# A change to a kernel

A Trainium2 kernel in Tile for eight cores. Each change is traced through the code before it is run; then its result is given, and at the end why.

## The inputs

From the reference program:

~~~python
D_MODEL = 1024
BATCH = 1
SEQ = 1024
DEPTH = 1
SB_HEADS = 8
SB_HEAD_DIM = 64
SB_WIDTH = SB_HEADS * SB_HEAD_DIM
Q_BLOCK = 128
HG_HEADS = 4
HG_KEY_DIM = 128
HG_VAL_DIM = 128
HG_KEY_WIDTH = HG_HEADS * HG_KEY_DIM
HG_WIDTH = HG_HEADS * HG_VAL_DIM
HG_CHUNK = 64
MIX_WIDTH = SB_WIDTH + HG_WIDTH
FFN_HIDDEN = -(-8 * D_MODEL // (3 * 256)) * 256
IN_SIZES = (SB_WIDTH, SB_WIDTH, SB_WIDTH, HG_KEY_WIDTH, HG_KEY_WIDTH,
            HG_WIDTH, HG_WIDTH, D_MODEL, D_MODEL)
IN_WIDTH = sum(IN_SIZES)
EPS = 1e-6
kernel_name = "stickbreaking_hgrn2_gated_hybrid_block"
_drawn_inputs = setup_float32
def setup_float32(seed: int = 0) -> dict:
    key = jax.random.key(0)
    ks = jax.random.split(key, 13)
    n = jax.random.normal
    f32 = jnp.float32
    return {
        "x": n(ks[0], (BATCH, SEQ, D_MODEL), f32),
        "norm1_g": 1.0 + 0.02 * n(ks[1], (DEPTH, D_MODEL), f32),
        "w_in": n(ks[2], (DEPTH, D_MODEL, IN_WIDTH), f32) * D_MODEL ** -0.5,
        "q_norm_g": 1.0 + 0.02 * n(ks[3], (DEPTH, SB_HEAD_DIM), f32),
        "k_norm_g": 1.0 + 0.02 * n(ks[4], (DEPTH, SB_HEAD_DIM), f32),
        "lb_table": 0.5 * n(ks[5], (DEPTH + 1, HG_KEY_WIDTH), f32),
        "hg_norm_g": 1.0 + 0.02 * n(ks[6], (DEPTH, HG_VAL_DIM), f32),
        "w_branch": n(ks[7], (DEPTH, MIX_WIDTH, D_MODEL), f32) * SB_WIDTH ** -0.5,
        "w_out": n(ks[8], (DEPTH, D_MODEL, D_MODEL), f32) * D_MODEL ** -0.5,
        "norm2_g": 1.0 + 0.02 * n(ks[9], (DEPTH, D_MODEL), f32),
        "w_ffn_gate": n(ks[10], (DEPTH, D_MODEL, FFN_HIDDEN), f32) * D_MODEL ** -0.5,
        "w_ffn_up": n(ks[11], (DEPTH, D_MODEL, FFN_HIDDEN), f32) * D_MODEL ** -0.5,
        "w_ffn_down": n(ks[12], (DEPTH, FFN_HIDDEN, D_MODEL), f32) * FFN_HIDDEN ** -0.5,
    }
def setup_float32(seed=0):
    import zlib
    import numpy as np
    out = dict(_drawn_inputs(seed))
    spreads = {}
    factors = {'norm1_g': 3.997,
     'q_norm_g': 23.23,
     'k_norm_g': 32.13,
     'lb_table': 2.899,
     'hg_norm_g': 8.0,
     'norm2_g': 12.999}
    for name, (base, spread) in spreads.items():
        noise = np.random.default_rng([zlib.crc32(name.encode()), seed]).standard_normal(out[name].shape)
        drawn = base * np.exp(spread * noise) if base else spread * noise
        out[name] = __import__('jax').numpy.asarray(drawn.astype(out[name].dtype))
    for name, factor in factors.items():
        out[name] = (out[name] * factor).astype(out[name].dtype)
    return out
def setup_inputs():
    return {k: jnp.asarray(v).astype(jnp.bfloat16) for k, v in setup_float32(0).items()}
~~~

## The kernel

This version passes the check below.

~~~python
import numpy as np
from contextlib import ExitStack
import concourse.bass as bass
import concourse.tile as tile
from concourse import mybir
F32 = mybir.dt.float32
F16 = mybir.dt.float16
BF = mybir.dt.bfloat16
U8 = mybir.dt.uint8
AF = mybir.ActivationFunctionType
OP = mybir.AluOpType
AX = mybir.AxisListType
G8 = [list(range(8))]
EPS = 1e-6
HID = 2816
def input_shard_spec():
    return {}
def _consts():
    i = np.arange(128)
    ident = np.eye(128, dtype=np.float16)
    lstrict = (i[:, None] > i[None, :]).astype(np.float16)
    ones = np.ones((128, 128), np.float16)
    f16 = np.stack([ident, lstrict, ones], axis=1)
    masks = []
    for lv in range(8):
        if lv == 0:
            m = i[:, None] == i[None, :]
        else:
            c = 1 << (lv - 1)
            same = (i[:, None] // (2 * c)) == (i[None, :] // (2 * c))
            m = same & ((i[:, None] // c) % 2 == 0) & ((i[None, :] // c) % 2 == 1)
        masks.append(m)
    u8 = np.stack(masks, axis=1).astype(np.uint8)
    return f16, u8
def kernel(tc, ins, outs):
    nc = tc.nc
    out = outs[0]
    V, S, P, T, D = nc.vector, nc.scalar, nc.gpsimd, nc.tensor, nc.sync
    pid = D.partition_id()
    h = pid // 2
    cf16, cu8 = _consts()
    cf_d = nc.inline_tensor(cf16, name="c_f16")
    cu_d = nc.inline_tensor(cu8, name="c_u8")
    par = np.arange(8) % 2
    par_d = nc.inline_tensor(np.stack([1 - par, par], axis=1).astype(np.float32), name="c_par")
    vh4 = (V.partition_id() % 2) * 4
    vbase = (vh4, 4 - vh4)
    tpid = T.partition_id()
    tslot = (tpid // 2) * 2
    spid = S.partition_id()
    ppid = P.partition_id()
    sh4 = (spid % 2) * 4
    sbase = (sh4, 4 - sh4)
    dh = (pid % 2) * 512
    dbase = (dh, 512 - dh)
    x_in = ins["x"][0]
    w_in = ins["w_in"][0].rearrange("(k p) n -> p k n", p=128)
    w_br = ins["w_branch"][0].rearrange("(k p) n -> p k n", p=128)
    w_o = ins["w_out"][0].rearrange("(k p) n -> p k n", p=128)
    w_g = ins["w_ffn_gate"][0].rearrange("(k p) n -> p k n", p=128)
    w_u = ins["w_ffn_up"][0].rearrange("(k p) n -> p k n", p=128)
    w_d = ins["w_ffn_down"][0].rearrange("(k p) n -> p k n", p=128)
    NPRE = 3
    with ExitStack() as top:
        pp = top.enter_context(tc.sbuf_pool(name="persist", bufs=1))
        ps = top.enter_context(tc.psum_pool(name="ps", bufs=1))
        def mm(shape=(128, 512), dt=F32):
            return ps.tile(list(shape), dt, name="mm", tag="mm", bufs=3)
        def hgp(shape=(128, 4, 128), dt=F32):
            return ps.tile(list(shape), dt, name="hgp", tag="hgp", bufs=2)
        def tp(shape, dt):
            return ps.tile(list(shape), dt, name="tp", tag="tp", bufs=1)
        def acc(shape):
            return ps.tile(list(shape), F32, name="acc", tag="acc", bufs=2)
        cf = pp.tile([128, 3, 128], F16, name="cf")
        cm = pp.tile([128, 8, 128], U8, name="cm")
        ident, lstrict, ones = cf[:, 0, :], cf[:, 1, :], cf[:, 2, :]
        identb = pp.tile([128, 128], BF, name="identb")
        nhalf = pp.tile([128, 16], F32, name="nhalf")
        V.memset(nhalf[:], -0.5)
        wz = pp.tile([128, 512], BF, name="wz")
        V.memset(wz[:], 0.0)
        wt = pp.tile([128, 16], F32, name="wt")
        S.activation(wt[:], nhalf[:], AF.Tanh)
        wp = acc([128, 512])
        T.matmul(wp[:, 0:128], lhsT=wz[:, 0:128], rhs=wz[:, bass.ds(tslot, 128)], start=True, stop=True)
        V.memset(wt[:, bass.ds(vh4, 1)], 0.0)
        for i in range(14):
            T.matmul(wp[:], lhsT=wz[:, 0:128], rhs=wz[:], start=True, stop=True)
        xown = pp.tile([128, 1024], BF, name="xown")
        wbr = pp.tile([128, 8, 1024], BF, name="wbr")
        wo = pp.tile([128, 8, 1024], BF, name="wo")
        osend = pp.tile([128, 8, 64], BF, name="osend")
        orecv = pp.tile([128, 8, 64], BF, name="orecv")
        xs = pp.tile([128, 8, 3, 128], F16, name="xs")
        xr = pp.tile([128, 8, 3, 128], F16, name="xr")
        Es = pp.tile([128, 128], BF, name="Es")
        Er = pp.tile([128, 8, 128], BF, name="Er")
        msk = pp.tile([128, 2], F32, name="msk")
        scr = pp.tile([1, 128], BF, name="scr")
        vecs = pp.tile([128, 24], BF, name="vecs")
        vecf = pp.tile([128, 32], F32, name="vecf")
        ngb = pp.tile([128, 128], BF, name="ngb")
        wgt = [pp.tile([128, 8, 512], BF, name=f"wgt{c}", tag=f"wgt{c}") for c in range(NPRE)]
        wup = [pp.tile([128, 8, 512], BF, name=f"wup{c}", tag=f"wup{c}") for c in range(NPRE)]
        def rms_pow(dst, ssq, n, width):
            V.tensor_scalar(dst, ssq, 1.0 / n, EPS, op0=OP.mult, op1=OP.add)
            return P.tensor_tensor(out=dst, in0=dst, in1=nhalf[:, 0:width], op=OP.pow)
        with tc.sbuf_pool(name="early", bufs=1) as pe, tc.sbuf_pool(name="ph1", bufs=1) as p1, tc.sbuf_pool(name="work", bufs=2) as wk, ExitStack() as ph1x:
            wtok = pe.tile([128, 8, 192], BF, name="wtok")
            wqf = pe.tile([128, 8, 256], BF, name="wqf")
            wig = pe.tile([128, 8, 256], BF, name="wig")
            wgs = pe.tile([128, 8, 256], BF, name="wgs")
            xr_ = [p1.tile([128, 8, 512], BF, name=f"xr{hf}", tag=f"xr{hf}") for hf in range(2)]
            S.dma_start(out=vecs[:, 0:8], in_=ins["norm1_g"][0].rearrange("(k p) -> p k", p=128))
            S.dma_start(out=wqf[:, :, 128:256], in_=w_in[:, :, bass.ds(2048 + (spid // 2) * 128, 128)])
            S.dma_start(out=cf[:], in_=cf_d[:])
            for r in range(2):
                P.dma_start(out=vecs[:, 19 + r:20 + r], in_=ins["lb_table"][r, bass.ds((ppid // 2) * 128, 128)].rearrange("(p o) -> p o", o=1))
            for hf in range(2):
                P.dma_start(out=vecs[64 * hf:64 * hf + 64, 16:17], in_=ins["q_norm_g"][0].rearrange("(p o) -> p o", o=1))
                P.dma_start(out=vecs[64 * hf:64 * hf + 64, 17:18], in_=ins["k_norm_g"][0].rearrange("(p o) -> p o", o=1))
            def ldx(sl):
                for kq in range(2):
                    D.dma_start(out=xr_[sl][:, 4 * kq:4 * kq + 4, :], in_=x_in[bass.ds(dbase[sl], 512), kq * 512:kq * 512 + 512], transpose=True)
            ldx(0)
            D.dma_start(out=wqf[:, :, 0:128], in_=w_in[:, :, bass.ds(1536 + h * 128, 128)])
            for j, base in enumerate((0, 512, 1024)):
                D.dma_start(out=wtok[:, :, j * 64:(j + 1) * 64], in_=w_in[:, :, bass.ds(base + pid * 64, 64)])
            ldx(1)
            D.dma_start(out=cm[:], in_=cu_d[:])
            D.dma_start(out=msk[:], in_=par_d[bass.ds(pid, 1), :].to_broadcast([128, 2]))
            for j, base in enumerate((2560, 3072)):
                D.dma_start(out=wig[:, :, j * 128:(j + 1) * 128], in_=w_in[:, :, bass.ds(base + h * 128, 128)])
            for j, base in enumerate((3584, 4608)):
                D.dma_start(out=wgs[:, :, j * 128:(j + 1) * 128], in_=w_in[:, :, bass.ds(base + pid * 128, 128)])
            D.dma_start(out=ngb[:], in_=ins["hg_norm_g"][0:1, :].to_broadcast([128, 128]))
            D.dma_start(out=vecs[:, 8:16], in_=ins["norm2_g"][0].rearrange("(k p) -> p k", p=128))
            D.dma_start(out=xown[:], in_=x_in[bass.ds(pid * 128, 128), :])
            bulk = []
            for dst, src in [(wbr, w_br), (wo, w_o)]:
                bulk += [(dst[:, 2 * i:2 * i + 2], src[:, 2 * i:2 * i + 2]) for i in range(4)]
            for c in range(NPRE):
                for dst, src in ((wgt[c], w_g), (wup[c], w_u)):
                    bulk += [(dst[:, 4 * i:4 * i + 4], src[:, 4 * i:4 * i + 4, 512 * c:512 * c + 512]) for i in range(2)]
            ticks = []
            def issue(pieces):
                for dst, src in pieces:
                    if len(done) < 3:
                        D.dma_start(out=dst, in_=src)
                    else:
                        tick = D.dma_start(out=scr[0:1, 2 * len(done):2 * len(done) + 2], in_=done[-2][0:1, 0, 0:2])
                        ticks.append(tick)
                        if len(ticks) > 1:
                            with tc.issue_after(ticks[-2].ins):
                                D.dma_start(out=dst, in_=src)
                        else:
                            D.dma_start(out=dst, in_=src)
                    done.append(dst)
            done = []
            issue(bulk)
            g1, g2 = vecf[:, 0:8], vecf[:, 8:16]
            V.tensor_copy(g1, vecs[:, 0:8])
            xT = pp.tile([128, 2, 8, 512], BF, name="xT", tag="xT")
            rstd = p1.tile([128, 8], F32, name="rstd")
            rb = pe.tile([128, 2, 512], F32, name="rb")
            pw_ = []
            dgl = []
            csl = []
            prl = []
            fql = []
            def xprep(hf):
                for k in range(8):
                    with (tc.issue_after(dgl[0].ins) if hf else ExitStack()):
                        V.tensor_scalar(xT[:, hf, k, :], xr_[hf][:, k, :], g1[:, k:k + 1], None, op0=OP.mult)
            def stats(hf):
                sq = pe.tile([128, 8, 512], BF, name="sq", tag="sq")
                for q in range(4):
                    xs_ = xr_[hf][:, 2 * q:2 * q + 2, :]
                    if q % 2 == 0 or (hf == 1 and q == 1):
                        S.activation(sq[:, 2 * q:2 * q + 2, :], xs_, AF.Square)
                    else:
                        with (tc.issue_after(dgl[0].ins) if hf else ExitStack()):
                            V.tensor_tensor(out=sq[:, 2 * q:2 * q + 2, :], in0=xs_, in1=xs_, op=OP.mult)
                pss = tp((128, 512), F32)
                for k in range(8):
                    if hf == 0:
                        for _ in range(5 if k == 4 else 1):
                            T.matmul(wp[:], lhsT=wz[:, 0:128], rhs=wz[:], start=True, stop=True)
                    for b in range(4):
                        cs = T.matmul(pss[:, b:b + 1], lhsT=sq[:, k, b * 128:(b + 1) * 128], rhs=ones[:, 0:1],
                                      start=b == 0 and k == 0, stop=b == 3 and k == 7)
                csl.append(cs)
                pw_.append(rms_pow(rstd[:, 4 * hf:4 * hf + 4], pss[:, 0:4], 1024, 4))
                dg = pe.tile([128, 4, 128], F16, name="dg", tag="dg")
                for b in range(4):
                    d = V.tensor_scalar(dg[:, b, :], ident, rstd[:, 4 * hf + b:4 * hf + b + 1], None, op0=OP.mult)
                dgl.append(d)
                prb = tp((128, 512), F32)
                pr = T.matmul(prb[:], lhsT=ones, rhs=dg[:].rearrange("p b f -> p (b f)"), start=True, stop=True)
                prl.append(pr)
                S.activation(rb[:, hf, :], prb[:], AF.Copy)
            omlb = vecf[:, 22:24]
            gqk = vecf[:, 21:22]
            def lbprep():
                V.tensor_copy(vecf[:, 19:21], vecs[:, 19:21])
                lt = vecf[:, 24:25]
                V.tensor_tensor(out=lt, in0=vecf[:, 20:21], in1=vecf[:, 19:20], op=OP.subtract)
                S.activation(lt, lt, AF.Tanh, scale=0.5)
                V.tensor_scalar(vecf[:, 22:23], lt, 0.25, 0.25, op0=OP.mult, op1=OP.add)
                V.tensor_scalar(vecf[:, 23:24], vecf[:, 22:23], -1.0, None, op0=OP.mult)
                V.tensor_scalar(vecf[:, 25:26], vecf[:, 22:23], -1.0, 1.0, op0=OP.mult, op1=OP.add)
            fT = p1.tile([128, 512], F32, name="fT")
            Kd = p1.tile([128, 512], F16, name="Kd")
            Qd = p1.tile([128, 512], F16, name="Qd")
            ig = p1.tile([128, 4, 256], F16, name="ig")
            last_th = []
            def fq():
                hl, nhl, omh = vecf[:, 22:23], vecf[:, 23:24], vecf[:, 25:26]
                pf = mm()
                for k in range(8):
                    with (tc.issue_after(csl[0].ins) if k > 3 else ExitStack()):
                        pfm = T.matmul(pf[:], lhsT=wqf[:, k, 128:256], rhs=xT[:, 0, k, :], start=k == 0, stop=k == 7)
                pq = mm()
                for k in range(8):
                    with tc.issue_after((prl[0] if k > 3 else csl[0]).ins):
                        pqm = T.matmul(pq[:], lhsT=wqf[:, k, 0:128], rhs=xT[:, 0, k, :], start=k == 0, stop=k == 7)
                fql.append(pqm)
                fin = pe.tile([128, 512], F32, name="fin", tag="fin")
                qsg = pe.tile([128, 512], F32, name="qsg", tag="qsg")
                qraw = pe.tile([128, 512], F32, name="qraw", tag="qraw")
                rbo = rb[:, 0, :]
                V.tensor_tensor(out=fin[:], in0=pf[:], in1=rbo, op=OP.mult)
                S.activation(fin[:], fin[:], AF.Tanh, scale=0.5)
                V.tensor_tensor(out=qraw[:], in0=pq[:], in1=rbo, op=OP.mult)
                last_th.append(S.activation(qsg[:], qraw[:], AF.Tanh, scale=0.5))
                S.activation(Kd[:], fin[:], AF.Identity, scale=nhl, bias=hl)
                V.scalar_tensor_tensor(Qd[:], qsg[:], 1.0, qraw[:], op0=OP.add, op1=OP.mult)
                V.tensor_scalar(fT[:], fin[:], hl, omh, op0=OP.mult, op1=OP.add)
            def igproj():
                for jj in range(2):
                    pt = acc((128, 2, 256))
                    for j in range(2):
                        for k in range(8):
                            T.matmul(pt[:, j, :], lhsT=xT[:, 0, k, (2 * jj + j) * 128:(2 * jj + j) * 128 + 128], rhs=wig[:, k, :],
                                     start=k == 0, stop=k == 7)
                    for j in range(2):
                        S.activation(ig[:, 2 * jj + j, :], pt[:, j, :], AF.Copy, scale=rstd[:, 2 * jj + j:2 * jj + j + 1])
            def gates(hf):
                for j in range(2):
                    pg = acc((128, 512))
                    for k in range(8):
                        T.matmul(pg[:], lhsT=wgs[:, k, j * 128:(j + 1) * 128], rhs=xT[:, hf, k, :], start=k == 0, stop=k == 7)
                    V.tensor_tensor(out=xs[:, bass.ds(vbase[hf], 4), j, :], in0=pg[:].rearrange("p (s f) -> p s f", s=4), in1=rb[:, hf, :].rearrange("p (s f) -> p s f", s=4), op=OP.mult)
            At = p1.tile([128, 4, 128], BF, name="At")
            Tt = [fT[:]]
            def levels(hooks):
                for lv in range(8):
                    if lv in hooks:
                        hooks[lv]()
                    K3, Q3 = Kd[:], Qd[:]
                    if lv == 1:
                        V.tensor_tensor(out=Q3, in0=Q3, in1=Tt[0], op=OP.mult)
                    pa = hgp()
                    for j in range(4):
                        T.matmul(pa[:, j, :], lhsT=K3[:, j * 128:(j + 1) * 128], rhs=Q3[:, j * 128:(j + 1) * 128],
                                 start=True, stop=True)
                    if lv > 0:
                        c = 1 << (lv - 1)
                        m = 512 // (2 * c)
                        Kv = K3.rearrange("p (m two c) -> p m two c", two=2, c=c)
                        Qv = Q3.rearrange("p (m two c) -> p m two c", two=2, c=c)
                        Tv = Tt[0].rearrange("p (m two) -> p m two", two=2)
                        V.tensor_tensor(out=Qv[:, :, 1, :], in0=Qv[:, :, 1, :],
                                        in1=Tv[:, :, 0].unsqueeze(2).to_broadcast([128, m, c]), op=OP.mult)
                        P.tensor_tensor(out=Kv[:, :, 0, :], in0=Kv[:, :, 0, :],
                                        in1=Tv[:, :, 1].unsqueeze(2).to_broadcast([128, m, c]), op=OP.mult)
                        nT = p1.tile([128, m], F32, name=f"T_{lv}")
                        P.tensor_tensor(out=nT[:], in0=Tv[:, :, 0], in1=Tv[:, :, 1], op=OP.mult)
                        Tt[0] = nT[:]
                    mb = cm[:, lv, :].unsqueeze(1).to_broadcast([128, 4, 128])
                    if lv == 0:
                        V.tensor_tensor(out=At[:], in0=pa[:], in1=mb, op=OP.mult)
                    elif lv == 7:
                        S.activation(At[0:64, :, 64:128], pa[0:64, :, 64:128], AF.Copy)
                    elif lv == 6:
                        for i in range(2):
                            S.activation(At[64 * i:64 * i + 32, :, 64 * i + 32:64 * i + 64], pa[64 * i:64 * i + 32, :, 64 * i + 32:64 * i + 64], AF.Copy)
                    else:
                        V.copy_predicated(At[:], mb, pa[:])
            vq = p1.tile([128, 8, 192], F16, name="vq")
            qn = pe.tile([128, 8, 64], F16, name="qn")
            kn = pe.tile([128, 8, 64], F16, name="kn")
            qT = p1.tile([64, 1024], F16, name="qT")
            kT = p1.tile([64, 1024], F16, name="kT")
            rq = p1.tile([128, 8], F32, name="rq")
            rk = p1.tile([128, 8], F32, name="rk")
            def tokmm(hf):
                for b in range(4 * hf, 4 * hf + 4):
                    pt = hgp((128, 192)) if b == 3 else mm((128, 192))
                    for k in range(8):
                      with tc.issue_after(fql[0].ins):
                        T.matmul(pt[:], lhsT=xT[:, hf, k, (b % 4) * 128:(b % 4) * 128 + 128], rhs=wtok[:, k, :],
                                 start=k == 0, stop=k == 7)
                    S.activation(vq[:, bass.ds(sbase[hf] + b % 4, 1), :].rearrange("p o f -> p (o f)"), pt[:], AF.Copy, scale=rstd[:, b:b + 1])
            def toknorm(hf):
                bsl = slice(4 * hf, 4 * hf + 4)
                bs = slice(hf * 512, hf * 512 + 512)
                j2 = pe.tile([128, 4, 128], BF, name="j2", bufs=2)
                ss2 = pe.tile([128, 8], F32, name="ss2", bufs=2)
                t = tp([64, 2, 4, 128], F16)
                S.activation(j2[:], vq[:, bsl, 0:128], AF.Square)
                V.tensor_reduce(out=ss2[:].rearrange("p (a b) -> p b a", a=2), in_=j2[:].rearrange("p b (a f) -> p b a f", a=2), op=OP.add, axis=AX.X)
                rms_pow(rk[:, bsl], ss2[:, 4:8], 64, 4)
                rms_pow(rq[:, bsl], ss2[:, 0:4], 64, 4)
                V.tensor_tensor(out=kn[:, bsl, :], in0=vq[:, bsl, 64:128], in1=rk[:, bsl].unsqueeze(2).to_broadcast([128, 4, 64]), op=OP.mult)
                t = tp([64, 2, 4, 128], F16)
                for i in range(4):
                    T.transpose(t[:, 1, i, :], kn[:, 4 * hf + i, :], ident)
                S.activation(kT[:, bs], t[:, 1].rearrange("p a b -> p (a b)"), AF.Copy)
                V.tensor_tensor(out=qn[:, bsl, :], in0=vq[:, bsl, 0:64], in1=rq[:, bsl].unsqueeze(2).to_broadcast([128, 4, 64]), op=OP.mult)
                for i in range(4):
                    T.transpose(t[:, 0, i, :], qn[:, 4 * hf + i, :], ident)
                V.tensor_scalar(qT[:, bs], t[:, 0].rearrange("p a b -> p (a b)"), gqk[0:64], None, op0=OP.mult)
            sp, nl = {}, {}
            last_sp = [None]
            spa = [p1.tile([128, 4096], BF, name=f"spa{b}", tag=f"xr{b}") for b in range(2)] + [p1.tile([128, 1024], BF, name="spc")]
            spb = [spa[b // 4][:, b % 4 * 1024:b % 4 * 1024 + 1024] for b in range(9)]
            place = {}
            for (H, i), (b, o, n) in {(0, 0): (0, 0, 512), (0, 1): (1, 0, 384), (0, 3): (1, 768, 128), (0, 2): (2, 0, 256),
                                      (1, 6): (2, 512, 256), (1, 5): (3, 0, 384), (1, 7): (3, 768, 128), (1, 4): (4, 0, 512),
                                      (1, 3): (5, 0, 512), (1, 2): (6, 0, 512), (1, 1): (7, 0, 512), (1, 0): (8, 0, 512)}.items():
                place[H, i] = (spb[b][:, o:o + n], spb[b][:, o + n:o + 2 * n])
            def scores(H):
                for i in range(4 * H + 3, -1, -1):
                    t0 = max(512 * H, 128 * i)
                    n = 512 * H + 512 - t0
                    z = mm()
                    T.matmul(z[:, 0:n], lhsT=kT[:, i * 128:(i + 1) * 128], rhs=qT[:, t0:t0 + n],
                             start=True, stop=True)
                    sp[H, i], nl[H, i] = place[H, i]
                    with tc.issue_after(last_th[-1].ins):
                        S.activation(sp[H, i][:], z[:, 0:n], AF.Softplus)
                    last_sp[0] = S.activation(nl[H, i][:], z[:, 0:n], AF.Softplus, scale=-1.0)
                    if t0 == 128 * i:
                        P.affine_select(out=sp[H, i][:, 0:128], in_=sp[H, i][:, 0:128], pattern=[[1, 128]],
                                        compare_op=OP.is_gt, fill=0.0, base=0, channel_multiplier=-1)
                        P.affine_select(out=nl[H, i][:, 0:128], in_=nl[H, i][:, 0:128], pattern=[[1, 128]],
                                        compare_op=OP.is_gt, fill=30000.0, base=0, channel_multiplier=-1)
            stats(0)
            xprep(0)
            lbprep()
            fq()
            tokmm(0)
            V.tensor_copy(identb[:], ident)
            stats(1)
            xprep(1)
            with tc.issue_after(pw_[1].ins):
                P.memset(Er[:, 0, 0:1], 0.0)
                P.memset(xs[:, :, 2, :], 0.0)
            tokmm(1)
            V.tensor_copy(vecf[:, 8:18], vecs[:, 8:18])
            V.scalar_tensor_tensor(gqk, vecf[:, 16:17], 0.125, vecf[:, 17:18], op0=OP.mult, op1=OP.mult)
            xoT = pp.tile([128, 8, 128], BF, name="xoT")
            toT = tp((128, 8, 128), BF)
            for k in range(8):
                T.transpose(toT[:, k, :], xown[:, k * 128:(k + 1) * 128], identb[:])
            S.activation(xoT[:], toT[:], AF.Copy)
            gat = pe.tile([128, 4, 128], F32, name="gat", tag="qsg")
            def gatprep():
                last_th.append(S.activation(gat[:], ig[:, :, 128:256], AF.Tanh, scale=0.5))
                V.scalar_tensor_tensor(gat[:], gat[:], 1.0, ig[:, :, 128:256], op0=OP.add, op1=OP.mult)
                V.scalar_tensor_tensor(gat[:], gat[:], 0.25, ngb[:].unsqueeze(1).to_broadcast([128, 4, 128]), op0=OP.mult, op1=OP.mult)
            levels({1: lambda: toknorm(0), 5: lambda: toknorm(1)})
            igproj()
            gatprep()
            scores(0)
            kt = tp([128, 4, 128], F16)
            for j in range(4):
                T.transpose(kt[:, j, :], Kd[:, j * 128:(j + 1) * 128], ident)
            ktS = wk.tile([128, 4, 128], F16, name="ktS", bufs=1)
            V.tensor_copy(ktS[:], kt[:])
            pS = hgp()
            for j in range(4):
                T.matmul(pS[:, j, :], lhsT=ktS[:, j, :], rhs=ig[:, j, 0:128], start=True, stop=True)
            ohg = hgp()
            St = [p1.tile([128, 128], F32, name=f"St{j}") for j in range(3)]
            Sb = None
            for j in range(4):
                T.matmul(ohg[:, j, :], lhsT=At[:, j, :], rhs=ig[:, j, 0:128], start=j == 0, stop=False)
                if Sb is not None:
                    T.matmul(ohg[:, j, :], lhsT=Qd[:, j * 128:(j + 1) * 128], rhs=Sb[:], start=False, stop=False)
                if j == 0:
                    V.tensor_copy(St[0][:], pS[:, 0, :])
                else:
                    V.scalar_tensor_tensor(St[j][:] if j < 3 else Es[:], St[j - 1][:], Tt[0][:, j:j + 1], pS[:, j, :], op0=OP.mult, op1=OP.add)
                if j < 3:
                    Sb = wk.tile([128, 128], BF, name="Sb")
                    P.tensor_copy(Sb[:], St[j][:])
            scores(1)
            cc = ph1x.enter_context(tc.collective(replica_groups=G8, shared_outs=[Er[:], xr[:], orecv[:]], sems=3))
            inc = cc.remote_dma_broadcast_einops(Er[:], Es[:], remote_sem=cc.sems[0], repeat="R p f -> S p R f")
            cc.wait_inc(cc.sems[0], inc, acquire=[Er[:]])
            osb = acc([128, 8, 64])
            first = [True]
            def weights(H):
                A = None
                for i in range(4 * H + 3, -1, -1):
                    t0 = max(512 * H, 128 * i)
                    n = 512 * H + 512 - t0
                    pw = mm()
                    T.matmul(pw[:, 0:n], lhsT=ident, rhs=nl[H, i][:], start=True, stop=False)
                    T.matmul(pw[:, 0:n], lhsT=lstrict, rhs=sp[H, i][:], start=False, stop=A is None)
                    if A is not None:
                        an = A.shape[1]
                        T.matmul(pw[:, n - an:n], lhsT=ones, rhs=A[:], start=False, stop=True)
                    w = wk.tile([128, 512], F16, name="w")
                    with tc.issue_after(last_sp[0].ins):
                        S.activation(w[:, 0:n], pw[:, 0:n], AF.Exp, scale=-1.0)
                    if i > 0:
                        if A is None:
                            A = sp[H, i]
                        else:
                            nA = wk.tile([128, n], BF, name=f"A{n}")
                            an = A.shape[1]
                            V.tensor_tensor(out=nA[:, n - an:n], in0=A[:], in1=sp[H, i][:, n - an:n], op=OP.add)
                            if an < n:
                                V.tensor_copy(nA[:, 0:n - an], sp[H, i][:, 0:n - an])
                            A = nA
                    for j in range(n // 128):
                        tb = t0 // 128 + j
                        T.matmul(osb[:, tb, :], lhsT=w[:, j * 128:(j + 1) * 128], rhs=vq[:, i, 128:192],
                                 start=first[0], stop=(H == 1 and i == 0 and j == n // 128 - 1))
                        first[0] = False
            gates(0)
            gates(1)
            Tc = p1.tile([128, 4], F32, name="Tc")
            P.tensor_copy(Tc[:, 0:1], msk[:, 1:2])
            for j in range(1, 4):
                P.tensor_tensor(out=Tc[:, j:j + 1], in0=Tc[:, j - 1:j], in1=Tt[0][:, j - 1:j], op=OP.mult)
            QE = p1.tile([128, 512], F16, name="QE")
            for j in range(4):
                V.tensor_scalar(QE[:, j * 128:(j + 1) * 128], Qd[:, j * 128:(j + 1) * 128], Tc[:, j:j + 1], None, op0=OP.mult)
            for j in range(4):
                emm = T.matmul(ohg[:, j, :], lhsT=QE[:, j * 128:(j + 1) * 128], rhs=Er[:, bass.ds(tslot, 1), :].rearrange("p o f -> p (o f)"), start=False, stop=j == 3)
            wx = pp.tile([128, 2, 8, 512], BF, name="wx", tag="xT")
            wgt.append(wx[:, 0])
            wup.append(wx[:, 1])
            extra = []
            for a, src in enumerate((w_g, w_u)):
                extra += [(wx[:, a, 4 * i:4 * i + 4, :], src[:, 4 * i:4 * i + 4, 512 * NPRE:512 * NPRE + 512]) for i in range(2)]
            issue(extra)
            with tc.issue_after(emm.ins):
                weights(0)
            osq = pe.tile([128, 4, 128], F32, name="osq", tag="fin")
            ssh = p1.tile([128, 4], F32, name="ssh")
            rsh = p1.tile([128, 4], F32, name="rsh")
            hsq = S.activation(osq[:], ohg[:], AF.Square)
            V.tensor_reduce(out=ssh[:], in_=osq[:], op=OP.add, axis=AX.X)
            rms_pow(rsh[:], ssh[:], 512, 4)
            V.tensor_tensor(out=gat[:], in0=gat[:], in1=ohg[:], op=OP.mult)
            hx = V.tensor_tensor(out=xs[:, bass.ds(vh4, 4), 2, :], in0=gat[:], in1=rsh[:].unsqueeze(2).to_broadcast([128, 4, 128]), op=OP.mult)
            inc = cc.remote_dma_broadcast_einops(xr[:].rearrange("p r j f -> p r (j f)"), xs[:].rearrange("p r j f -> p r (j f)"),
                                                 remote_sem=cc.sems[1], rearrange="R p S f -> S p R f")
            cc.wait_inc(cc.sems[1], inc, acquire=[xr[:]])
            with tc.issue_after(emm.ins), tc.issue_after(hsq.ins):
                weights(1)
            with tc.issue_after(hx.ins):
                V.tensor_copy(osend[:], osb[:])
            inc = cc.remote_dma_broadcast_einops(orecv[:], osend[:], remote_sem=cc.sems[2], rearrange="R p S f -> S p R f")
            cc.wait_inc(cc.sems[2], inc, acquire=[orecv[:]])
        with tc.sbuf_pool(name="ph2w", bufs=1, reuse_waits="tile") as p2w, tc.sbuf_pool(name="ph2", bufs=1, reuse_waits="tile") as p2:
            wgt += [p2w.tile([128, 8, min(512, HID - 512 * c)], BF, name=f"wgt{c}") for c in range(NPRE + 1, 6)]
            wup += [p2w.tile([128, 8, min(512, HID - 512 * c)], BF, name=f"wup{c}") for c in range(NPRE + 1, 6)]
            tick = D.dma_start(out=scr[0:1, 60:62], in_=orecv[0:1, 0, 0:2])
            for c in range(NPRE + 1, 6):
                n = wup[c].shape[2]
                with tc.issue_after(tick.ins):
                    D.dma_start(out=wgt[c][:], in_=w_g[:, :, 512 * c:512 * c + n])
                    D.dma_start(out=wup[c][:], in_=w_u[:, :, 512 * c:512 * c + n])
            wdn = [None] * 6
            def ldd(c):
                n = min(4, 22 - 4 * c)
                if c < 2:
                    wdn[c] = p2.tile([128, n, 1024], BF, name=f"wdn{c}")
                else:
                    t = ("wgt%d", "wup%d")[c % 2] % (c // 2 - 1)
                    wdn[c] = pp.tile([128, n, 1024], BF, name=t + "d", tag=t)
                with tc.issue_after(tick.ins):
                    D.dma_start(out=wdn[c][:], in_=w_d[:, 4 * c:4 * c + n, :])
            mixT = [p2.tile([128, 4, 128], F16, name=f"mixT{g}") for g in range(2)]
            m1 = [p2.tile([128, 4, 128], F16, name=f"m1_{g}") for g in range(2)]
            m2 = [p2.tile([128, 4, 128], F16, name=f"m2_{g}") for g in range(2)]
            for j in (1, 0):
                S.activation(xr[:, :, j, :], xr[:, :, j, :], AF.Tanh, scale=0.5)
            ohs = p2.tile([128, 4, 128], F16, name="ohs")
            xh = xr[:, :, 2, :].rearrange("p (h r) f -> p h r f", r=2)
            V.tensor_tensor(out=ohs[:], in0=xh[:, :, 0, :], in1=xh[:, :, 1, :], op=OP.add)
            t2 = tp([128, 4, 128], F16)
            for j in range(4):
                T.transpose(t2[:, j, :], ohs[:, j, :], ident)
            ohT = p2.tile([128, 4, 128], F16, name="ohT")
            S.activation(ohT[:], t2[:], AF.Copy)
            for g in range(2):
                pb = hgp()
                for j in range(4):
                    for k in range(4):
                        cs = slice((4 * g + j) * 128, (4 * g + j + 1) * 128)
                        T.matmul(pb[:, j, :], lhsT=wbr[:, 4 + k, cs], rhs=ohT[:, k, :], start=k == 0, stop=k == 3)
                V.scalar_tensor_tensor(m2[g][:], xr[:, 4 * g:4 * g + 4, 1, :], 1.0, pb[:], op0=OP.add, op1=OP.mult)
            t1 = tp([128, 4, 128], BF)
            for j in range(4):
                T.transpose(t1[:, j, :], orecv[:, 2 * j:2 * j + 2, :], identb[:])
            osT = p2.tile([128, 4, 128], BF, name="osT")
            V.tensor_copy(osT[:], t1[:])
            for g in range(2):
                pa = mm((128, 4, 128))
                for j in range(4):
                    for k in range(4):
                        cs = slice((4 * g + j) * 128, (4 * g + j + 1) * 128)
                        T.matmul(pa[:, j, :], lhsT=wbr[:, k, cs], rhs=osT[:, k, :], start=k == 0, stop=k == 3)
                V.scalar_tensor_tensor(m1[g][:], xr[:, 4 * g:4 * g + 4, 0, :], 1.0, pa[:], op0=OP.add, op1=OP.mult)
                V.tensor_tensor(out=mixT[g][:], in0=m1[g][:], in1=m2[g][:], op=OP.add)
            ph = [acc([128, 4, 128]) for q in range(2)]
            hT = [p2.tile([128, 4, 128], F32, name=f"hT{q}") for q in range(2)]
            hgT = [p2.tile([128, 4, 128], BF, name=f"hgT{q}") for q in range(2)]
            phS = [p2.tile([128, 4, 128], F16, name=f"phS{q}") for q in range(2)]
            sqT = [p2.tile([128, 4, 128], F16, name=f"sqT{q}") for q in range(2)]
            for g in range(2):
                for q in range(2):
                    for j in range(4):
                        for k in range(4):
                            cs = slice((4 * q + j) * 128, (4 * q + j + 1) * 128)
                            T.matmul(ph[q][:, j, :], lhsT=wo[:, 4 * g + k, cs], rhs=mixT[g][:, k, :],
                                     start=g == 0 and j == 0 and k == 0, stop=g == 1 and j == 3 and k == 3)
            rh = p2.tile([128, 1], F32, name="rh")
            sh = tp([128, 512], F32)
            for q in range(2):
                V.scalar_tensor_tensor(hT[q][:], ph[q][:], 0.5, xoT[:, 4 * q:4 * q + 4, :], op0=OP.mult, op1=OP.add)
                V.tensor_tensor(out=hgT[q][:], in0=hT[q][:], in1=g2[:, 4 * q:4 * q + 4].unsqueeze(2).to_broadcast([128, 4, 128]), op=OP.mult)
                S.activation(sqT[q][:], hT[q][:], AF.Square, scale=1.0 / 32)
                S.activation(phS[q][:], ph[q][:], AF.Copy, scale=0.5)
            for k in range(8):
                T.matmul(sh[:, 0:1], lhsT=sqT[k // 4][:, k % 4, :], rhs=ones[:, 0:1], start=k == 0, stop=k == 7)
            V.tensor_scalar(rh[:], sh[:, 0:1], EPS, None, op0=OP.add)
            P.tensor_tensor(out=rh[:], in0=rh[:], in1=nhalf[:, 0:1], op=OP.pow)
            dgh = p2.tile([128, 128], F16, name="dgh")
            P.tensor_scalar(dgh[:], ident, rh[:], None, op0=OP.mult)
            T.matmul(sh[:, 128:256], lhsT=ones, rhs=dgh[:], start=True, stop=True)
            rb2 = p2.tile([128, 128], F32, name="rb2")
            V.tensor_copy(rb2[:], sh[:, 128:256])
            hres = p2.tile([128, 1024], F32, name="hres")
            aT = p2.tile([128, 22, 128], BF, name="aT")
            for c in range(6):
                nb = wup[c].shape[2] // 128
                pg = mm((128, 4, 128))
                pu = hgp()
                for j in range(nb):
                    for k in range(8):
                        T.matmul(pg[:, j, :], lhsT=wgt[c][:, k, j * 128:(j + 1) * 128], rhs=hgT[k // 4][:, k % 4, :], start=k == 0, stop=k == 7)
                for j in range(nb):
                    for k in range(8):
                        T.matmul(pu[:, j, :], lhsT=wup[c][:, k, j * 128:(j + 1) * 128], rhs=hgT[k // 4][:, k % 4, :], start=k == 0, stop=k == 7)
                sg = p2.tile([128, 4, 128], F32, name="sg", tag="sg", bufs=2)
                V.tensor_tensor(out=sg[:, 0:nb, :], in0=pg[:, 0:nb, :], in1=rb2[:].unsqueeze(1).to_broadcast([128, nb, 128]), op=OP.mult)
                S.activation(sg[:, 0:nb, :], sg[:, 0:nb, :], AF.Silu)
                V.tensor_tensor(out=aT[:, 4 * c:4 * c + nb, :], in0=sg[:, 0:nb, :], in1=pu[:, 0:nb, :], op=OP.mult)
                if c < 3:
                    ldd(2 * c)
                    ldd(2 * c + 1)
                if c < 2:
                    t3 = mm([128, 4, 128], F16)
                    for k in range(4):
                        T.transpose(t3[:, k, :], phS[c][:, k, :], ident)
                    V.tensor_tensor(out=hres[:, c * 512:c * 512 + 512], in0=t3[:].rearrange("p a b -> p (a b)"),
                                    in1=xown[:, c * 512:c * 512 + 512], op=OP.add)
            n0 = 0
            widths = (256, 256, 256, 256)
            every = [pp.tile([128, 8, w], BF, name=f"every{i}", tag=("wgt2", "wup2")[i]) for i, w in enumerate(widths[:2])]
            every += [p2.tile([128, 8, w], BF, name=f"every{i + 2}") for i, w in enumerate(widths[2:])]
            with tc.collective(replica_groups=G8, shared_outs=[e[:] for e in every], sems=4) as cc:
                for i, w in enumerate(widths):
                    ns = slice(n0, n0 + w)
                    n0 += w
                    po = acc([128, w])
                    for j in range(22):
                        T.matmul(po[:], lhsT=aT[:, j, :], rhs=wdn[j // 4][:, j % 4, ns], start=j == 0, stop=j == 21)
                    osum = p2.tile([128, w], BF, name=f"osum{i}")
                    V.scalar_tensor_tensor(osum[:], po[:], rh[:], hres[:, ns], op0=OP.mult, op1=OP.add)
                    inc = cc.remote_dma_broadcast_einops(every[i][:], osum[:], remote_sem=cc.sems[i], repeat="R p f -> S p R f")
                    cc.wait_inc(cc.sems[i], inc, acquire=[every[i][:]])
                    D.dma_start(out=out[0, :, ns].rearrange("(r p) f -> p r f", r=8), in_=every[i][:])
~~~

## The check

Each version is built for the chip and then run in the instruction-level simulator with its race detector on. The run must end, and the outputs must be finite and agree with the reference within bounds. A version can fail by a data race, a semaphore race, a deadlock, NaN or inf, wrong values, a read of memory that it has not written, or a refusal by the build. The simulator fills memory that was never written with NaN and refuses most reads of bytes that still belong to an earlier tile. Tile gives a tile its slot at its first write; tiles of one tag take their slots in the order in which the code first writes them, while other ready work may be reordered; a deadlock over slots is found when the kernel is built.

## Change 1, to the kernel above

~~~diff
--- before.py
+++ after.py
@@ -3,6 +3,8 @@
 import concourse.bass as bass
 import concourse.tile as tile
 from concourse import mybir
+from concourse.libnrt import PhysicalAddress, logical_to_physical_core_id
+from concourse.replica_groups import get_dma_mask_from_physical
 F32 = mybir.dt.float32
 F16 = mybir.dt.float16
 BF = mybir.dt.bfloat16
@@ -579,6 +581,7 @@
             every = [pp.tile([128, 8, w], BF, name=f"every{i}", tag=("wgt2", "wup2")[i]) for i, w in enumerate(widths[:2])]
             every += [p2.tile([128, 8, w], BF, name=f"every{i + 2}") for i, w in enumerate(widths[2:])]
             with tc.collective(replica_groups=G8, shared_outs=[e[:] for e in every], sems=4) as cc:
+                osums = []
                 for i, w in enumerate(widths):
                     ns = slice(n0, n0 + w)
                     n0 += w
@@ -587,6 +590,22 @@
                         T.matmul(po[:], lhsT=aT[:, j, :], rhs=wdn[j // 4][:, j % 4, ns], start=j == 0, stop=j == 21)
                     osum = p2.tile([128, w], BF, name=f"osum{i}")
                     V.scalar_tensor_tensor(osum[:], po[:], rh[:], hres[:, ns], op0=OP.mult, op1=OP.add)
-                    inc = cc.remote_dma_broadcast_einops(every[i][:], osum[:], remote_sem=cc.sems[i], repeat="R p f -> S p R f")
-                    cc.wait_inc(cc.sems[i], inc, acquire=[every[i][:]])
-                    D.dma_start(out=out[0, :, ns].rearrange("(r p) f -> p r f", r=8), in_=every[i][:])
+                    osums.append(osum)
+                for arm in tc.SwitchCoreId([mybir.EngineType.Pool, mybir.EngineType.SP], n=256):
+                    rank = arm.logical % 8
+                    phys = [logical_to_physical_core_id(arm.logical - rank + r, arm.node_id_4) for r in range(8)]
+                    if rank == 0:
+                        cc.wait_entry_barrier(synchronizes=[e[:] for e in every])
+                        for i in range(4):
+                            inc = sum(get_dma_mask_from_physical(phys[r], phys[0]).bit_count() for r in range(1, 8))
+                            cc.wait_inc(cc.sems[i], inc, acquire=[every[i][:]])
+                        n0 = 0
+                        for i, w in enumerate(widths):
+                            D.dma_start(out=out[0, 0:128, n0:n0 + w], in_=osums[i][:])
+                            D.dma_start(out=out[0, 128:1024, n0:n0 + w].rearrange("(r p) f -> p r f", r=7), in_=every[i][:, 1:8, :])
+                            n0 += w
+                    else:
+                        to = PhysicalAddress.from_phys(phys[0], node_id=arm.node_id_4)
+                        for i in range(4):
+                            cc.remote_dma(every[i][:, rank, :], osums[i][:], remote_sem=cc.sems[i], pid=to.pnc, routing_id=to.rid,
+                                          dma_engine_mask=get_dma_mask_from_physical(phys[rank], phys[0]))
~~~

### Trace

1. The hunks in order.
   - Imports: adds `PhysicalAddress`, `logical_to_physical_core_id` and `get_dma_mask_from_physical`. No buffer is touched.
   - Before the width loop: `osums = []`, a Python list.
   - Inside the loop: the broadcast, its `wait_inc` and the output DMA leave. `osums.append(osum)` stays behind.
   - After the loop: `tc.SwitchCoreId` over Pool and SP with 256 arms. Rank 0 waits and writes `out`. Ranks 1 to 7 send with `cc.remote_dma` into `every[i][:, rank, :]`. It touches the four `cc.sems`, the four `every` tiles, the four `osum` tiles and DRAM `out`.

2. Tile lifetimes: does keeping four `osum` tiles overrun a slot?
   - They are written as `name=f"osum{i}"` in `p2` with no shared tag, so `osum0` to `osum3` each had a slot already.
   - One is 256 × 2 = 512 bytes per partition. The space is unchanged, since no new tile is declared.
   - `po` uses `acc` with two bufs. Trips 0 and 2 share a slot, as do 1 and 3; trip 2 needs trip 0's `V.scalar_tensor_tensor` to have read `po`, and that reader comes earlier in code order. No cycle arises.

3. Do the `every` slots still hold live weights?
   - `every0` takes tag `wgt2` and `every1` takes `wup2`.
   - `ldd(2)` to `ldd(5)` give tags `wgt0`, `wup0`, `wgt1`, `wup1`. The tags `wgt2` and `wup2` therefore last held `wgt[2]` and `wup[2]`, read by the c = 2 gate and up matmuls.
   - `every0` needs 8 × 256 × 2 = 4096 bytes in a slot of 8 × 512 × 2 = 8192.
   - A remote sender must not land before the receiver's c = 2 matmuls are done. Rank 0 sends nothing, and it has an explicit `cc.wait_entry_barrier(synchronizes=[e[:] for e in every])`, which names all four tiles. The senders' side lies inside `cc.remote_dma` on the same collective, whose `shared_outs` are these tiles. The printed lines show no omitted tile, so the slot handover has a named line.

4. The source of each send: is `osum` complete when it leaves?
   - `V.scalar_tensor_tensor(osum[:], po[:], ...)` writes it, and `cc.remote_dma(..., osums[i][:], ...)` reads that same tile. Tile records the dependency from VectorE to the issuing engine.
   - The local read in rank 0, `in_=osums[i][:]`, follows the same write through the same tracking. This closes at the tracked access.

5. Indices, by ranks.
   - Rank 1 writes `every[i][:, 1, :]`, shape [128, 256], from `osums[i]`, [128, 256]. Rank 4 writes slot 4 and rank 7 writes slot 7. No two senders overlap.
   - Rank 0 reads `every[i][:, 1:8, :]`, shape [128, 7, 256]. The destination `out[0, 128:1024, n0:n0 + w]` with r = 7 has 896 = 7 × 128 rows and becomes [128, 7, 256]. Slot r lands in rows 128r to 128r + 127, which are core r's tokens, as `xown` was loaded from `pid * 128`.
   - Slot 0 is never written, and no line reads it: rows 0 to 127 come from `osums[i]`.
   - Columns for i = 0, 1, 3 start at 0, 256 and 768. `n0` is reset in the arm, so the last trip ends at 1024. Rank 0's `out` is complete.

6. Semaphore counts: can rank 0's wait pass early or never?
   - Per width, seven senders each raise `cc.sems[i]` with the mask `get_dma_mask_from_physical(phys[r], phys[0])`.
   - The receiver sums the bit counts of the same seven masks, with the same source and destination arguments. If a sender contributes one increment per masked engine, the target is exactly the sum.
   - The Trainium skill states that each participating DMA engine's last descriptor posts a strongly ordered +1 after its data. That agrees with a bit count; the fill to 16 it describes for local HWDGE belongs to the issuing sequencer.
   - Each width has its own semaphore, so a later width cannot fill an earlier wait. Only the full sum meets it, so all seven must land.

7. Does serial waiting deadlock?
   - Rank 0's arm runs its four waits before its output DMAs. Senders have no wait on rank 0 after the entry barrier, so no circle forms.
   - In rank 0 all four `osum` values are computed before the switch, on PE and VectorE, which are not switched engines.
   - For other arm groups, `arm.logical - rank + r` picks cores 8 to 15 and so on. For arm 0 to 7 the base is 0.

8. Engine legality. `D.dma_start` runs on SP with bf16 source and presumably bf16 `out`, as the removed line had the same dtypes. DMA touches SBUF and DRAM only; no PSUM is involved. The innermost run is 512 bytes.

9. What left with the removed block? Formerly every core executed `D.dma_start(out=out[0, :, ns]..., in_=every[i][:])` after receiving all eight pieces.
   - Who writes `out` on rank 3 now? The `else` arm contains only `cc.remote_dma` into core 0's `every`. Nothing names `out`.
   - `out = outs[0]` is this core's output argument, and no earlier line in the kernel writes it. Ranks 1 to 7 therefore end with no byte of `out` written.
   - Could rank 0's write serve them? Its destination is its own `out`; no remote address appears in those DMAs. Unless the output is one buffer or only core 0's copy is compared, seven copies stay as the simulator fills never-written memory, which is NaN.
   - The check says that the outputs must be finite. The printed lines do not say whether it reads one core's output or all eight. The earlier code's broadcast to every core treats `out` as needed in full on each.

10. Weighing. Slots, indices, counts and the barrier hold on the printed lines. The strongest finding is step 9, certain on every schedule if all cores' outputs are compared: seven outputs are never written and would read as NaN. If only core 0's copy is compared, the version gives the right values. The forecast is NaN in the outputs of cores 1 to 7, with real room for a pass.

Verdict before the run: it produces NaN or inf (chance of passing: 41 in 100).

### Result

The version passed the check.

## Why change 1 passed

A near version read memory that it had not written, or went out of bounds:

~~~text
concourse.bass_interp.WorkerFailure: Worker process crashed during simulation: 3 (exit code 1), 4 (exit code 1), 7 (exit code 1), 8 (exit code 1)
Worker 3 raised RuntimeError: Attempt to read data for sbuf tensor every0_1623 (id: 147) accessed memory that's potentially conflicting with
- wgt2_152 (line 106, id: 28)
(The other workers' errors are in this exception's `raised`, and on stderr.)
~~~

From that version to this one:

~~~diff
--- before.py
+++ after.py
@@ -592,6 +592,5 @@
                     V.scalar_tensor_tensor(osum[:], po[:], rh[:], hres[:, ns], op0=OP.mult, op1=OP.add)
                     osums.append(osum)
-                    D.dma_start(out=out[0, 0:128, ns], in_=osum[:])
-                for arm in tc.SwitchCoreId([mybir.EngineType.Pool], n=256):
+                for arm in tc.SwitchCoreId([mybir.EngineType.Pool, mybir.EngineType.SP], n=256):
                     rank = arm.logical % 8
                     phys = [logical_to_physical_core_id(arm.logical - rank + r, arm.node_id_4) for r in range(8)]
@@ -601,4 +600,9 @@
                             inc = sum(get_dma_mask_from_physical(phys[r], phys[0]).bit_count() for r in range(1, 8))
                             cc.wait_inc(cc.sems[i], inc, acquire=[every[i][:]])
+                        n0 = 0
+                        for i, w in enumerate(widths):
+                            D.dma_start(out=out[0, 0:128, n0:n0 + w], in_=osums[i][:])
+                            D.dma_start(out=out[0, 128:1024, n0:n0 + w].rearrange("(r p) f -> p r f", r=7), in_=every[i][:, 1:8, :])
+                            n0 += w
                     else:
                         to = PhysicalAddress.from_phys(phys[0], node_id=arm.node_id_4)
@@ -606,6 +610,2 @@
                             cc.remote_dma(every[i][:, rank, :], osums[i][:], remote_sem=cc.sems[i], pid=to.pnc, routing_id=to.rid,
                                           dma_engine_mask=get_dma_mask_from_physical(phys[rank], phys[0]))
-                n0 = 0
-                for i, w in enumerate(widths):
-                    D.dma_start(out=out[0, 128:1024, n0:n0 + w].rearrange("(r p) f -> p r f", r=7), in_=every[i][:, 1:8, :])
-                    n0 += w
~~~

Rows 128 to 1023 of the output are read from `every`, which the change fills on rank 0 alone. The place most easily broken is that read: `in_=every[i][:, 1:8, :]`. On rank 0 it waits, because `cc.wait_inc(cc.sems[i], inc, acquire=[every[i][:]])` holds later reads of that buffer until the full count of seven senders. The peers' writes over the old `wgt2` and `wup2` bytes come from `cc.remote_dma` on the same collective, whose `shared_outs` are these tiles. Slot 0 is unwritten and unread, since rows 0 to 127 come from `osums[i]`.

In the near version the read of slots 1 to 7 stood after the `SwitchCoreId` join, so every core ran it. Only core 0 is sent anything. After the join a dependent waits for the largest count of any arm, which the join pads up elsewhere: the wait is met there, but no bytes arrive. The message names `every0_1623` against `wgt2_152`, and `every0` carries tag `wgt2`. The failing workers are likely cores of nonzero rank; the message gives no ranks. Here the read sits under `if rank == 0:`, and `SP`, which issues it, joined the switch. The rule, as the check states it: most reads of bytes that still belong to an earlier tile are refused.

On a chip. No chip run of this version is shown, and a pass in the simulator leaves that open.

The trace in hindsight. Step 9 went wrong. It rightly found that nothing on ranks 1 to 7 writes `out`, but then took from the old broadcast that every core's copy is needed. The pass shows that the check needs no write of `out` by ranks 1 to 7; whether it reads core 0's copy alone or one shared buffer is not printed. The design pointed that way: under `if rank == 0:` the arm writes all 1024 rows, `out[0, 0:128, ...]` and `out[0, 128:1024, ...]`, while the `else` arm only sends. That is a plain gather to one core.

Step 7 is also false in saying that rank 0 "runs its four waits before its output DMAs". `cc.wait_inc` executes nothing by default; it makes later accesses of the `acquire=` buffer wait. The DMA of `osums[i]` is not held by it.

No step asked what the arm's position does for the read of `every`: inside the rank 0 arm it is safe, after the join seven cores would read a tile never filled. Steps 3, 5 and 6 close the slots, rows and counts correctly.

To carry over. When a change turns an all-core broadcast into a gather to one core, check that each read of the gathered tile lies inside the arm of the core that receives it, since a padded count after the join brings no data.
